# A change to a kernel

A Trainium2 kernel in raw Bass for eight cores. Each change is traced through the code before it is run; then its result is given, and at the end why.

## The inputs

From the reference program:

~~~python
D_MODEL = 2048
BATCH = 8
SEQ = 2048
DEPTH = 1
MIX_WIDTH = D_MODEL
POOL_WIDTH = D_MODEL // 2
POOL_WINDOWS = (2, 4, 8, 16)
POOL_GROUP = POOL_WIDTH // len(POOL_WINDOWS)
RET_WIDTH = MIX_WIDTH - POOL_WIDTH
RET_HEADS = 4
RET_HEAD_DIM = RET_WIDTH // RET_HEADS
RET_CHUNK = 128
ROPE_BASE = 10000.0
D_FF = -(-8 * D_MODEL // (3 * 256)) * 256
IN_WIDTH = POOL_WIDTH + 4 * RET_WIDTH
N_MOD = 6
EPS = 1e-6
kernel_name = 'hybrid_pool_retention_encoder_block'
def setup_inputs(seed: int = 0) -> dict:
    key = jax.random.key(seed)
    ks = jax.random.split(key, 20)
    f32 = jnp.float32
    L = DEPTH
    def nrm(k, shape, fan_in):
        return jax.random.normal(k, shape, f32) * (fan_in ** -0.5)
    base = np.log(-np.log(1.0 - 2.0 ** (-5.0 - np.arange(RET_HEADS)))).astype(np.float32)
    return {
        'x': jax.random.normal(ks[0], (BATCH, SEQ, D_MODEL), f32),
        'c': jax.random.normal(ks[1], (BATCH, D_MODEL), f32),
        'w_ada': nrm(ks[2], (L, D_MODEL, N_MOD * D_MODEL), D_MODEL),
        'b_ada': 0.02 * jax.random.normal(ks[3], (L, N_MOD * D_MODEL), f32),
        'norm1_g': 1.0 + 0.02 * jax.random.normal(ks[4], (L, D_MODEL), f32),
        'w_in': nrm(ks[5], (L, D_MODEL, IN_WIDTH), D_MODEL),
        'pool_w': nrm(ks[6], (L, len(POOL_WINDOWS), POOL_GROUP, POOL_GROUP), POOL_GROUP),
        'pool_scale': 1.0 + 0.02 * jax.random.normal(ks[7], (L, POOL_WIDTH), f32),
        'ret_decay_fwd': jnp.asarray(base)[None, :] + 0.05 * jax.random.normal(ks[8], (L, RET_HEADS), f32),
        'ret_decay_bwd': jnp.asarray(base)[None, :] + 0.05 * jax.random.normal(ks[9], (L, RET_HEADS), f32),
        'w_out': nrm(ks[10], (L, MIX_WIDTH, D_MODEL), MIX_WIDTH),
        'norm2_g': 1.0 + 0.02 * jax.random.normal(ks[11], (L, D_MODEL), f32),
        'w_gate': nrm(ks[12], (L, D_MODEL, D_FF), D_MODEL),
        'w_up': nrm(ks[13], (L, D_MODEL, D_FF), D_MODEL),
        'w_down': nrm(ks[14], (L, D_FF, D_MODEL), D_FF),
        'final_g': 1.0 + 0.02 * jax.random.normal(ks[15], (D_MODEL,), f32),
    }
~~~

## The kernel

This version passes the check below. Parts that the changes do not touch are left out, as marked.

~~~python
import numpy as np
import concourse.bass as bass
import concourse.mybir as mybir
from concourse.bass_utils import run_bass_kernel_spmd
F32 = mybir.dt.float32
BF16 = mybir.dt.bfloat16
U8 = mybir.dt.uint8
ALU = mybir.AluOpType
AF = mybir.ActivationFunctionType
AX = mybir.AxisListType
S = 2048
D = 2048
KC = 16
DFF = 5632
NFC = 44
NCH = 16
NH = 4
DH = 256
EPS = 1e-6
NCORES = 8
NDS = 6
NJP = NFC // 2
LN16 = -2.772588722239781
class Tally:
    def __init__(self, nc):
        self.nc = nc
        self.handle = {}
        self.count = {}
        self.value = {}
        self.final = False
    def sem(self, name):
        if name not in self.handle:
            self.handle[name] = self.nc.alloc_semaphore(name)
        return self.handle[name]
    def done(self, name, *event, by=1):
        h = self.sem(name)
        self.count[name] = self.count.get(name, 0) + by
        if event:
            if self.final:
                assert self.value[event] == (name, self.count[name]), event
            else:
                assert event not in self.value, event
                self.value[event] = (name, self.count[name])
        return h, by
    def landed(self, name, *event):
        return self.done(name, *event, by=16)
    def at(self, *event):
        if not self.final:
            return None, 1
        name, v = self.value[event]
        return self.handle[name], v
class Waits:
    def __init__(self, e):
        self.e = e
        self.top = {}
    def wait_ge(self, sem, v):
        if self.top.get(id(sem), 0) < v:
            self.top[id(sem)] = v
            self.e.wait_ge(sem, v)
class Count:
    def wait_ge(self, *a, **k):
        return self
    then_inc = matmul = transpose = activation = tensor_copy = tensor_tensor = tensor_scalar = wait_ge
    scalar_tensor_tensor = reciprocal = reduce_sum = memset = dma_start = wait_ge
class Arena:
    def __init__(self, nc, nbytes):
        self.t = nc.alloc_sbuf_tensor("arena", [128, nbytes], U8)
        self.n = nbytes
        self.off = 0
    def take(self, n):
        o = self.off
        self.off += (n + 63) // 64 * 64
        assert self.off <= self.n, f"SBUF arena overflow {self.off}>{self.n}"
        return o
    def at(self, off, shape, dtype, parts=128):
        esz = 2 if dtype == BF16 else 4
        ne = int(np.prod(shape))
        assert off + ne * esz <= self.n
        ap = self.t[0:parts, off:off + ne * esz].bitcast(dtype)
        if len(shape) == 2:
            ap = ap.rearrange("p (a b) -> p a b", b=shape[1])
        elif len(shape) == 3:
            ap = ap.rearrange("p (a b c) -> p a b c", b=shape[1], c=shape[2])
        return ap
    def alloc(self, shape, dtype, parts=128):
        esz = 2 if dtype == BF16 else 4
        return self.at(self.take(int(np.prod(shape)) * esz), shape, dtype, parts)
def v256(ap):
    return ap.rearrange("p (a b) -> p a b", b=256)
def v512(ap):
    return ap.rearrange("p (a b) -> p a b", b=512)
WIN_ORDER = [("p", 3), ("p", 2), ("p", 1), ("p", 0)] + [(c, h) for h in range(NH) for c in ("k", "v", "q", "g")]
WIN_BASE = {"p": 0, "q": 1024, "k": 2048, "v": 3072, "g": 4096}
WIN_SLOT = ["W0", "W1", "A0", "W1", "A0", "W0", "W1", "A0", "W0", "W1", "A0", "W0", "W1", "A0", "W0", "W1", "A0", "W0", "W1", "A0"]
SHIFT_SLOT = ["W2", "A1", "KVa", "KVb", "W2", "A1", "KVa", "W2"]
LANES = [(v, col) for v in (3, 4, 2) for col in range(KC)]
WO_ORDER = (0, 1, 3, 2, 4, 5, 6, 7)
GU_SEQ = [(0, 0), (0, 2), (0, 3), (1, 0), (1, 2), (1, 3), (0, 1), (1, 1)] + [(jp, tt) for jp in range(2, NJP) for tt in range(4)]
class Plan:
    def __init__(self):
        self.steps = []
        self.freed = {b: None for b in range(8)}
        self.ngrp = 0
        self.grp_of = {}
        self.v_grp = {}
        self.g_grp = {}
        self.rope_of = {}
        self.s32_of = {}
        self.slab_end = {}
        self.tile_end = {}
        self.late = []
        self.kdt_used = {}
        self.cast_of = {}
        self.ns32 = 0
        self.nrope = 0
        self.ncs = 0
        self.nlane = 0
        self.nada = 0
        self.nwin = 0
        self.nstg = 0
        self.stat_used = {}
        self.nstat = 0
        self.opening()
        self.pools()
        self.heads()
        self.outproj()
        self.gateup()
        self.down()
    def add(self, *step):
        self.steps.append(step)
    def bank(self, b, *emptied_by):
        prior, self.freed[b] = self.freed[b], emptied_by
        return prior
    def stat(self, *used_by):
        s_ = self.nstat % 16
        self.nstat += 1
        prior, self.stat_used[s_] = self.stat_used.get(s_), used_by
        return s_, prior
    def grp(self, key, tile):
        g = self.ngrp
        self.ngrp += 1
        self.slab_end[key] = ("grp", g)
        self.tile_end[tile] = ("grp", g)
        return g, g % 3, self.bank(g % 3, "ev", g)
    def mod_slab(self, v, cb, bank):
        self.add("mod", v, cb, bank, self.bank(bank, "modT", v) if cb == 0 else None)
    def ada_load(self):
        if self.nada < 8:
            self.add("adaload", self.nada)
            self.nada += 1
    def lane_load(self):
        if self.nlane < len(LANES):
            self.add("laneload", self.nlane)
            self.nlane += 1
    def mod_jobs(self):
        for cb in range(8):
            self.mod_slab(0, cb, 3)
            if cb != 3:
                self.ada_load()
            yield
        for i in range(len(LANES)):
            self.add("laneA", i)
            yield
            self.add("laneB", i)
            self.lane_load()
            yield
    def mod_step(self):
        if self.nmod < 8 + 2 * len(LANES):
            next(self.jobs)
            self.nmod += 1
    def xload(self, m):
        self.add("xload", m)
    def norm(self, m):
        self.add("nrm", m, *self.stat("xn", m))
    def xtr(self, m):
        if m < NCH:
            self.add("xtr", m, self.bank(4, "hT", m, 0), self.bank(5, "hT", m, 1))
    def norm_ahead(self, m):
        if m < NCH:
            self.norm(m)
            if m + 4 < NCH:
                self.xload(m + 4)
    def prefetch(self, upto):
        while self.nwin < min(upto, len(WIN_ORDER)):
            self.add("winload", self.nwin)
            self.nwin += 1
    def pool_group(self, gi, fc, tt):
        g, b, fr = self.grp(("p", gi), tt)
        self.grp_of["p", gi, fc, tt] = g
        self.add("pgrp", gi, fc, tt, g, b, fr)
    def pool_win(self, gi, fc):
        for part in range(max(1, gi) if gi != 1 else 2):
            self.add("pwin", gi, fc, part)
            yield
    def pool_lin(self, gi):
        for tt in range(4):
            k = self.nstg
            self.nstg += 1
            bk = [4 + (2 * (k + 1) + dc) % 4 for dc in range(2)]
            self.add("plin", gi, tt, k, bk, [self.bank(bk[dc], "plev", gi, tt, dc) for dc in range(2)])
            yield
    def tables(self):
        self.add("tab0")
        for h in range(NH):
            for item in range(5):
                self.add("tab", h, item)
                yield
    def opening(self):
        self.add("init")
        for cb in range(8):
# ... lines 211 to 223 left out
        self.nmod = 0
# ... lines 225 to 230 left out
        after = {0: (4,), 1: (5,), 2: (6, 7)}
# ... lines 232 to 253 left out
    def pools(self):
        tabs = self.tables()
        self.prefetch(4)
        for _ in range(4):
            self.mod_step()
        def stream_a():
            yield from self.pool_win(3, 1)
            yield from self.pool_lin(3)
            self.add("pwload", 1)
            yield from self.pool_win(2, 0)
            yield from self.pool_win(2, 1)
            yield from self.pool_lin(2)
            self.add("pwload", 0)
        sa_ = stream_a()
        order = [(1, fc, tt) for fc in range(2) for tt in range(4)] + [(0, fc, tt) for tt in range(4) for fc in range(2)]
        for i, (gi, fc, tt) in enumerate(order):
            if i % 2 == 1 and self.nmod < 8:
                self.mod_step()
            if i == 3:
                self.add("cload")
            self.pool_group(gi, fc, tt)
            next(sa_, None)
            if tt % 2 == 0:
# ... lines 277 to 286 left out
        for _ in sa_:
# ... lines 288 to 290 left out
        self.pool_tile_end = dict(self.tile_end)
        for tt in range(4):
            self.add("shift", tt)
        self.add("cact")
        for _ in range(3):
            self.lane_load()
    def cs_load(self):
        if self.ncs < 8 * NH:
            self.add("csload", self.ncs)
        self.ncs += 1
    def rope(self, c, h):
        for tt in range(4):
            i = self.nrope
            self.nrope += 1
            self.rope_of[i] = (c, h, tt)
            self.add("ropeA", c, h, tt, i, *self.grp((c, h), tt))
            yield
            self.add("ropeB", c, h, tt, i, *self.grp((c, h), tt))
            self.cs_load()
            yield
    def vals(self, h):
        for n2 in range(NCH // 2):
            g = self.grp(("v", h), n2 // 2)
            self.v_grp[h, n2] = g[0]
            self.add("vgrp", h, n2, *g)
            yield
    def gates(self, h):
        for tt in range(4):
            for fc in range(2):
                g = self.grp(("g", h), tt)
                self.g_grp[h, tt] = g[0]
                self.add("ggrp", h, tt, fc, *g)
                yield
    def flush(self):
        while self.late:
            self.add(*self.late.pop(0))
    def k_tr(self, h, ns_, dirn):
        j = (ns_[0] // 2) % 2
        self.add("ktr", h, ns_, dirn, self.bank(7, "kdt", h, dirn, ns_[-1]), self.kdt_used.get(j))
        for n in ns_:
            self.cast_of[h, dirn, n, "kdt"] = ("kdt", h, dirn, ns_[-1])
    def k_delta(self, h, n, dirn, first, bank):
        i = self.ns32
        self.ns32 += 1
        self.s32_of[i] = (h, dirn, n)
        self.add("kdelta", h, n, dirn, first, bank, i, self.cast_of[h, dirn, n, "kdt"], self.bank(bank, "S", i))
        self.kdt_used[(n // 2) % 2] = ("kdmm", h, dirn, n)
        self.late.append(("kcast", h, n, dirn, i))
    def bchain(self, h):
        prev = None
        for pr in [(14, 15), (12, 13), (10, 11), (8, 9), (6, 7), (4, 5), (2, 3), (1,), None]:
            if prev is not None:
                for q_, n in enumerate(sorted(prev, reverse=True)):
                    self.k_delta(h, n, "b", n == NCH - 1, 6 - q_)
            if pr is not None:
                self.k_tr(h, pr, "b")
                prev = pr
            else:
                self.k_tr(h, (0, 1), "f")
            yield
# ... lines 351 to 367 left out
    def alternate(self, ga, gb, lead=0, on_first=None):
        for _ in range(lead):
            next(ga)
            yield
        live = [gb, ga] if lead else [ga, gb]
        while live:
            for g in list(live):
                for _ in range(2):
                    try:
                        next(g)
                    except StopIteration:
                        live.remove(g)
                        if on_first is not None and len(live) == 1:
                            on_first()
                        break
                    yield
    def produce(self, gen, cons, rate):
        acc = 0.0
        while True:
            self.flush()
            try:
                next(gen)
            except StopIteration:
                return
            self.rounds += 1
            if (self.nmod - 8) * 108 < (self.rounds - 17) * 96:
                self.mod_step()
            acc += rate
            while acc >= 1.0:
                acc -= 1.0
                next(cons, None)
    def heads(self):
        def stream_b():
            for gi in (1, 0):
                yield from self.pool_win(gi, 0)
                yield from self.pool_win(gi, 1)
                for _ in range(2):
                    yield
                yield from self.pool_lin(gi)
        def both(a, b):
            for g in (a, b):
                for _ in g:
                    yield
        self.rounds = 0
# ... lines 412 to 424 left out
            self.produce(self.alternate(self.rope("q", h), self.gates(h), 4, lambda p_=pos: self.prefetch(p_ + 6)),
                         both(self.bchain(h), self.ocons), 0.8125)
            pos += 4
        while self.nmod < 8 + 2 * len(LANES):
            self.mod_step()
        self.add("a2")
    def outproj(self):
        self.live = True
        def out_round():
            if not self.live:
                return
            self.flush()
            if next(self.ocons, "end") == "end":
                self.live = False
        for i in WO_ORDER:
            self.add("woload", i)
        self.add("ctload", 0)
        self.add("x1load", 0)
        self.add("ctload", 1)
        self.add("x1load", 1)
        self.add("bcast", 2, [(0, self.bank(0, "bc", 2, 0)), (1, self.bank(1, "bc", 2, 1)),
                              (0, self.bank(0, "bc", 2, 2)), (1, self.bank(1, "bc", 2, 3))])
        out_round()
        while self.qdone < 0:
            out_round()
        late = None
        k = 0
        direct = False
        self.direct = {}
        for m in range(NCH):
            for db in range(4):
                self.flush()
                self.add("wout", m, db, k, k % 3, self.bank(k % 3, "wo", m, db))
                k += 1
                if late is not None and db == 0:
                    self.add("n2late", m - 1, late)
                    late = None
                if m > 0 and db in (1, 3):
                    if db == 1:
                        direct = not self.live and m - 1 >= 8
                    self.norm2_b(m - 1, db // 2, 3, direct)
                elif self.live:
                    out_round()
                    if m + 1 < NCH:
                        while self.qdone < m + 1:
                            out_round()
            s_, prior = self.stat("xn2", m)
            self.add("n2", m, s_, prior)
            late = s_
            if m + 2 < NCH:
                self.add("x1load", m + 2)
            if m % 2 == 1 and m // 2 + 2 < 8:
                self.add("ctload", m // 2 + 2)
            if m in (13, 14):
                self.add("preload", m - 13)
            if m == 7:
                assert not self.live
                self.add("h2load", 0)
        self.add("h2load", 1)
        self.add("n2late", NCH - 1, late)
    def norm2_b(self, m, half, b, direct):
        self.direct[m] = direct
        self.add("n2tr", m, half, b, direct, self.bank(b, "h2e", m, half))
    def ring_load(self, kind, key):
        k = len(self.ring)
        self.ring.append(key)
        self.add("ringload", k, kind, key)
        return k
# ... lines 493 to 496 left out
        def lanes():
            for cb in range(8):
                k = self.ring_load("ada", ("ada5", cb))
                for t_ in range(2):
                    self.add("glane", 2 * cb + t_, k, t_)
                    self.ring_end[k] = ("modT", 5, 2 * cb + t_)
                    yield
# ... lines 504 to 568 left out
def build_nc():
    nc = bass.Bass("TRN2", target_bir_lowering=False)
    def din(name, shape, dt=F32):
        return nc.dram_tensor(name, shape, dt, kind="ExternalInput").ap()
    x = din("x", [S, D])
    cT = din("cT", [128, KC])
    crow = din("crow", [D])
    w_ada = din("w_ada", [48, 128, 4096])
    b_ada = din("b_ada", [128, 6 * KC])
# ... lines 578 to 592 left out
    out = nc.dram_tensor("out", [S, D], F32, kind="ExternalOutput").ap()
    catT = nc.dram_tensor("catT", [8, 128, KC - 2, 256], BF16).ap()
    wsc = nc.dram_tensor("wsc", [4 * NDS, 128, 4096], BF16).ap()
    x1d = nc.dram_tensor("x1d", [S, D], F32).ap()
    h2d = nc.dram_tensor("h2d", [NCH, 128, KC * 128], BF16).ap()
    actd = nc.dram_tensor("actd", [4, 128, NFC * 512], BF16).ap()
    ar = Arena(nc, 207 * 1024)
    PS = [nc.alloc_psum_tensor(f"ps{i}", [128, 512], F32) for i in range(8)]
    PSB = [p[:, :].bitcast(BF16) for p in PS]
# ... lines 602 to 610 left out
    cact = ar.alloc((KC,), BF16)
    bT = ar.alloc((6, KC), F32)
    modT = ar.alloc((6, KC), F32)
# ... lines 614 to 622 left out
    o_W = [ar.take(8192) for _ in range(3)]
    o_X = ar.take(16384)
    o_hT = ar.take(65536)
    o_KV0 = ar.take(16384)
    o_CS = ar.take(8192)
# ... lines 628 to 635 left out
    L = S + 16
    LB = (L * 4 + 63) // 64 * 64
# ... lines 638 to 643 left out
    slab = {n_: ar.at(o_, (4096,), BF16) for n_, o_ in slab_at.items()}
    SC1 = [ar.at(o_, (4096,), BF16) for o_ in o_up + [o_sa, o_sb, o_po, o_W[2]]]
    c_bc = ar.at(o_X + 12288, (D,), BF16)
    junk = c_bc
    xh = [ar.at(o_X + i * 4096, (D,), BF16) for i in range(3)]
    hT = [ar.at(o_hT + t * 16384, (KC, 512), BF16) for t in range(4)]
    xt = [ar.at(o_, (D,), F32) for o_ in (o_KV0, o_KV0 + 8192, o_CS, o_RT)]
    c_in = ar.at(o_KV0 + 8192, (D,), F32)
    upad = [ar.at(o_, (L,), F32) for o_ in o_up]
    sa, sb = ar.at(o_sa, (L,), F32), ar.at(o_sb, (L,), F32)
    pooledT = ar.at(o_po, (2, S), BF16)
    stg = [ar.at(o_stg + i * 2048, (2, 2, 256), BF16) for i in range(2)]
    pw = [ar.at(o_pw + i * 1024, (2, 256), BF16) for i in range(2)]
    lane = [ar.at(o_, (2048,), BF16) for o_ in (o_W[2], o_W[2] + 4096, o_X + 8192)]
    kT = [ar.at(o_, (2, S), BF16) for o_ in (o_KV0, o_KV1)]
    vtok = [ar.at(o_ + 8192, (NCH, DH), BF16) for o_ in (o_KV0, o_KV1)]
    csb = [ar.at(o_CS + i * 4096, (2, 512), F32) for i in range(2)]
# ... lines 661 to 673 left out
    rstg = [ar.at(o_MISC + 11776 + i * 1024, (2, 256), BF16) for i in range(3)]
    assert o_MISC + 11776 + 3072 <= o_KV1
    b1 = modT[:, 0, :]
    wo = [ar.at(o_, (4096,), BF16) for o_ in (o_W[0], o_W[2], o_W[1], o_KV0 + 8192, o_CS, o_hT, o_hT + 8192, o_hT + 16384)]
    o_x1 = o_hT + 3 * 8192
    x1 = [ar.at(o_x1 + i * 8192, (D,), F32) for i in range(3)]
    g1_bc = ar.at(o_hT + 6 * 8192, (D,), F32)
# ... lines 681 to 699 left out
    plan = Plan()
    T = Tally(nc)
    done, landed, at = T.done, T.landed, T.at
    g_last = plan.slab_end["g", NH - 1]
    def st(s_, i):
        return stat[:, 4 * s_ + i:4 * s_ + i + 1]
    def nslab(jg):
        return min(8, NFC - jg * 8)
    def gu_slab(which, ld):
        return v256(pre[which] if ld is None else wo[ld[which] % 5])
    def tensor(e):
        w = Waits(e)
        def group(key, g, b, fr, fc, tt):
            if fr:
                w.wait_ge(*at(*fr))
            w.wait_ge(*at("win", *key))
            sl = v256(slab[WIN_SLOT[WIN_ORDER.index(key)]])
            for kc in range(KC):
                ins = e.matmul(PS[b][:, :], lhsT=sl[:, kc, fc * 128:(fc + 1) * 128], rhs=hT[tt][:, kc, :],
                               start=(kc == 0), stop=(kc == KC - 1))
            ins.then_inc(*done("pe", "grp", g))
        def shifted(tt):
            w.wait_ge(*at("sh", tt, 14))
            w.wait_ge(*at("sh", tt, 15))
        for kind, *a in plan.steps:
            if kind == "mod":
                v, cb, b, fr = a
                w.wait_ge(*at("cact1"))
                w.wait_ge(*at("ada", v, cb))
                if fr:
                    w.wait_ge(*at(*fr))
                sl = v256(SC1[cb] if v == 1 else slab[SHIFT_SLOT[cb]])
                for i in range(2):
                    for kc in range(KC):
                        ins = e.matmul(PS[b][:, 2 * cb + i:2 * cb + i + 1], lhsT=sl[:, kc, i * 128:(i + 1) * 128], rhs=cact[:, kc:kc + 1],
                                       start=(kc == 0), stop=(kc == KC - 1))
                ins.then_inc(*done("pe", "modmm", v, cb))
            elif kind == "xtr":
                m, *frs = a
# ... lines 739 to 815 left out
            elif kind == "outmm":
# ... lines 817 to 829 left out
                for i, (l_, r_) in enumerate(terms):
                    ins = e.matmul(PS[5][:, 0:256], lhsT=l_, rhs=r_, start=(i == 0), stop=(i == len(terms) - 1))
                ins.then_inc(*done("pe", "omm", h, n))
            elif kind == "outtr":
                h, n, fr = a
# ... lines 835 to 839 left out
                ins.then_inc(*done("pe", "otr", h, n))
            elif kind == "bcast":
                v, banks = a
                w.wait_ge(*at("modT", v, KC - 1))
                for q_, (b, fr) in enumerate(banks):
                    w.wait_ge(*at(*fr))
                    for i in range(4):
# ... lines 847 to 850 left out
            elif kind == "wout":
                m, db, k, b, fr = a
                mo = (m % 2) * 128
                w.wait_ge(*at("wo", db * 2))
                w.wait_ge(*at("wo", db * 2 + 1))
                w.wait_ge(*at("ct", m // 2))
                w.wait_ge(*at("ot", NH - 1, m))
                w.wait_ge(*at(*fr))
                for kc in range(KC):
# ... lines 860 to 915 left out
    def scalar(e):
        w = Waits(e)
        for kind, *a in plan.steps:
# ... lines 919 to 953 left out
            elif kind == "tab0":
                w.wait_ge(*at("dec"))
                e.activation(out=lg, in_=dec_sb, func=AF.Exp).then_inc(*done("act", "lg0"))
                w.wait_ge(*at("lg"))
                e.activation(out=cdec, in_=lg, func=AF.Exp, scale=128.0).then_inc(*done("act", "cdec"))
            elif kind == "tab":
                h, item = a
# ... lines 961 to 966 left out
                else:
                    o, i_ = kd[:, 4 * (item - 3) + h:4 * (item - 3) + h + 1], tm[:, 0:1]
                e.activation(out=o, in_=i_, func=AF.Exp).then_inc(*done("act", "tab", h, item))
            elif kind == "cact":
                w.wait_ge(*at("cin"))
                w.wait_ge(*at("modmm", 0, 7))
                e.activation(out=c_bc, in_=c_in, func=AF.Silu).then_inc(*done("act", "cbc"))
            elif kind == "shift":
                t, = a
                w.wait_ge(*at("modT", 0))
                w.wait_ge(*at(*plan.pool_tile_end[t]))
                for kc in range(2, KC, 3):
                    e.activation(out=hT[t][:, kc, :], in_=hT[t][:, kc, :], func=AF.Identity, bias=b1[:, kc:kc + 1]).then_inc(*done("act", "sh", t, kc))
            elif kind == "vgrp":
                h, n2, g, b, _ = a
                w.wait_ge(*at("grp", g))
                if h >= 2:
                    w.wait_ge(*at("omm", h - 2, NCH - 1))
                elif h == 0:
                    w.wait_ge(*at("cbc"))
                e.activation(out=vtok[h % 2][:, n2 * 2:n2 * 2 + 2, :], in_=PS[b][:, :].rearrange("p (a b) -> p a b", b=256),
                             func=AF.Copy).then_inc(*done("act", "ev", g))
            elif kind == "ggrp":
                h, tt, fc, g, b, _ = a
# ... lines 991 to 993 left out
                else:
                    w.wait_ge(*at("ot", h - 1, NCH - 1))
                e.activation(out=sgT[:, fc, tt * 512:(tt + 1) * 512], in_=PS[b][:, :], func=AF.Silu).then_inc(*done("act", "ev", g))
            elif kind == "ktr":
                h, ns_, dirn, _, used = a
                w.wait_ge(*at("ktr", h, dirn, ns_[-1]))
                w.wait_ge(*at("tab", NH - 1, 4))
                w.wait_ge(*at("pooled", 1, 1))
                if used:
# ... lines 1003 to 1022 left out
            elif kind == "outmm":
# ... lines 1024 to 1032 left out
                w.wait_ge(*at("oss", h, n))
                e.activation(out=st(s_, 1), in_=st(s_, 0), func=AF.Sqrt, scale=1.0 / DH, bias=epsb).then_inc(*done("act", "osd", h, n))
            elif kind == "outnorm":
                h, n, s_ = a
                w.wait_ge(*at("ors", h, n))
                e.activation(out=retn[n % 2], in_=PS[5][:, 0:256], func=AF.Copy, scale=st(s_, 2)).then_inc(*done("act", "retn", h, n))
            elif kind == "bcast":
                v, banks = a
                w.wait_ge(*at(*g_last))
                for q_, (b, _) in enumerate(banks):
                    w.wait_ge(*at("bcmm", v, q_))
                    e.activation(out=g1_bc[:, q_ * 512:(q_ + 1) * 512], in_=PS[b][:, :], func=AF.Copy).then_inc(*done("act", "bc", v, q_))
            elif kind == "n2":
                m, s_, prior = a
                w.wait_ge(*at("x1f", m, 3))
                if prior:
                    w.wait_ge(*at(*prior))
                w.wait_ge(*at("modT", *LANES[-1]))
                e.activation(out=junk, in_=x1[m % 3], func=AF.Square, accum_out=st(s_, 0)).then_inc(*done("act", "n2ss", m))
                w.wait_ge(*at("n2ss", m))
                e.activation(out=st(s_, 1), in_=st(s_, 0), func=AF.Sqrt, scale=1.0 / D, bias=epsb).then_inc(*done("act", "n2sd", m))
            elif kind == "n2tr":
                m, half, b, direct, _ = a
                if half == 0:
                    w.wait_ge(*at("a2"))
                    w.wait_ge(*at("n2tr", m, 0))
                    if direct:
                        w.wait_ge(*at("ot", NH - 1, NCH - 1))
                    elif m > 0:
                        w.wait_ge(*at("h2st", m - 1))
# ... lines 1063 to 1069 left out
            elif kind == "cact4":
                w.wait_ge(*at("cin4"))
                e.activation(out=c_bc, in_=c_in4, func=AF.Silu).then_inc(*done("act", "cbc4"))
            elif kind == "gu":
                q_, jp, tt, ld, sl = a
# ... lines 1075 to 1093 left out
    def vector(e):
        w = Waits(e)
        def lane_half(fl, i, half):
            sl = slice(half * 1024, half * 1024 + 1024)
            return e.scalar_tensor_tensor(out=fl[:, sl], in0=fl[:, sl], scalar=1.0, in1=c_bc[:, sl], op0=ALU.mult, op1=ALU.mult,
                                          accum_out=macc[:, i % 2, half:half + 1])
        def lane_sum(v, col, i):
            return e.scalar_tensor_tensor(out=modT[:, v, col:col + 1], in0=macc[:, i % 2, 0:1], scalar=macc[:, i % 2, 1:2],
                                          in1=bT[:, v, col:col + 1], op0=ALU.add, op1=ALU.add)
        def pool_part(gi, fc, part):
# ... lines 1104 to 1120 left out
            if part == (0, 1, 1, 2)[gi]:
# ... lines 1122 to 1128 left out
                for sd, c0 in ((0, 8), (1, S)):
                    ev = etmp[:, sd * 8:sd * 8 + 8]
                    e.tensor_tensor(out=ev, in0=cu[:, c0:c0 + 8], in1=edge_sb[:, gi, sd, :], op=ALU.mult).then_inc(*done("dve", "edged", gi, fc, sd))
                    w.wait_ge(*at("edged", gi, fc, sd))
                    e.tensor_tensor(out=po[:, c0 - 8:c0], in0=ev, in1=up[:, c0:c0 + 8],
                                    op=ALU.subtract).then_inc(*(done("dve", "pooled", gi, fc) if sd else done("dve")))
        for kind, *a in plan.steps:
# ... lines 1136 to 1139 left out
            elif kind == "mod":
                v, cb, b, _ = a
                if cb == 7:
                    w.wait_ge(*at("modmm", v, 7))
                    w.wait_ge(*at("bias"))
                    e.tensor_tensor(out=modT[:, v, :], in0=PS[b][:, 0:KC], in1=bT[:, v, :], op=ALU.add).then_inc(*done("dve", "modT", v))
            elif kind == "nrm":
                m, s_, _ = a
                w.wait_ge(*at("xsd", m))
# ... lines 1149 to 1202 left out
            elif kind == "shift":
                t, = a
                w.wait_ge(*at("modT", 0))
                w.wait_ge(*at(*plan.pool_tile_end[t]))
                for kc in range(KC):
                    if kc % 3 != 2:
                        e.tensor_scalar(out=hT[t][:, kc, :], in0=hT[t][:, kc, :], scalar1=b1[:, kc:kc + 1], scalar2=None,
                                        op0=ALU.add).then_inc(*done("dve", "sh", t, kc))
            elif kind == "laneA":
                i, = a
                w.wait_ge(*at("cbc"))
                w.wait_ge(*at("lane", i))
                if i >= 2:
                    w.wait_ge(*at("modT", *LANES[i - 2]))
                lane_half(lane[i % 3], i, 0).then_inc(*done("dve", "lane0", i))
            elif kind == "laneB":
                i, = a
                lane_half(lane[i % 3], i, 1).then_inc(*done("dve", "lane1", i))
                w.wait_ge(*at("lane1", i))
                lane_sum(*LANES[i], i).then_inc(*done("dve", "modT", *LANES[i]))
            elif kind == "ropeA":
                c, h, tt, i, g, b, _ = a
                w.wait_ge(*at("grp", g))
                w.wait_ge(*at("cs", i))
                if i == 0:
                    w.wait_ge(*at("tab", NH - 1, 4))
                else:
                    w.wait_ge(*at("roped", *plan.rope_of[i - 1]))
                e.tensor_tensor(out=rt[0], in0=PS[b][:, :], in1=csb[i % 2][:, 0, :], op=ALU.mult).then_inc(*done("dve"))
                e.tensor_tensor(out=rt[1], in0=PS[b][:, :], in1=csb[i % 2][:, 1, :], op=ALU.mult).then_inc(*done("dve", "ev", g))
# ... lines 1233 to 1280 left out
            elif kind == "outtr":
                h, n, _ = a
                ns = slice(n * 128, (n + 1) * 128)
                w.wait_ge(*at("otr", h, n))
                w.wait_ge(*at("ev", plan.g_grp[h, n // 4]))
                r4 = (n // 2) % 3
                if h == NH - 1:
# ... lines 1288 to 1296 left out
                e.tensor_tensor(out=dst, in0=PSB[3][:, 0:256].rearrange("p (a b) -> p a b", b=128), in1=sgT[:, :, ns],
                                op=ALU.mult).then_inc(*done("dve", "ot", h, n))
            elif kind == "a2":
                w.wait_ge(*at("modT", 4, KC - 1))
                w.wait_ge(*at("g2n"))
                e.scalar_tensor_tensor(out=a2, in0=modT[:, 4, :], scalar=1.0, in1=g2n_sb, op0=ALU.add, op1=ALU.mult).then_inc(*done("dve", "a2"))
            elif kind == "wout":
                m, db, k, b, _ = a
# ... lines 1305 to 1308 left out
                if k >= 2:
                    w.wait_ge(*at("x1f", (k - 2) // 4, (k - 2) % 4))
                e.tensor_tensor(out=tmpA[k % 2], in0=PS[b][:, :], in1=g1_bc[:, ds_], op=ALU.mult).then_inc(*done("dve", "wo", m, db))
                w.wait_ge(*at("wo", m, db))
                e.tensor_tensor(out=x1[m % 3][:, ds_], in0=x1[m % 3][:, ds_], in1=tmpA[k % 2], op=ALU.add).then_inc(*done("dve", "x1f", m, db))
            elif kind == "n2late":
# ... lines 1315 to 1388 left out
    def gpsimd(e):
        w = Waits(e)
        for kind, *a in plan.steps:
# ... lines 1392 to 1394 left out
            elif kind == "adaload":
                cb, = a
                n_ = SHIFT_SLOT[cb]
                if cb in (0, 4, 7):
                    w.wait_ge(*at("modmm", 1, 7) if cb == 0 else at("modmm", 0, 0 if cb == 4 else 4))
                elif cb == 1:
                    w.wait_ge(*at("xT", 14, 1))
                    w.wait_ge(*at("xsd", 15))
                elif cb == 5:
                    w.wait_ge(*at("modmm", 0, 1))
                elif cb == 6:
                    w.wait_ge(*at("modmm", 0, 2))
                else:
                    w.wait_ge(*at("xn", 12 if cb == 2 else 13))
                e.dma_start(out=slab[n_], in_=w_ada[cb]).then_inc(*landed("d" + n_, "ada", 0, cb))
            elif kind == "laneload":
                i, = a
                v, col = LANES[i]
                if i >= 3:
                    w.wait_ge(*at("lane1", i - 3))
                else:
                    w.wait_ge(*at("modmm", 0, 7))
                e.dma_start(out=lane[i % 3], in_=w_ada[v * 8 + col // 2][:, (col % 2) * 2048:(col % 2) * 2048 + 2048]).then_inc(*landed(f"dln{i % 3}", "lane", i))
            elif kind == "winload":
                i, = a
                n_ = WIN_SLOT[i]
                same = [j for j in range(i) if WIN_SLOT[j] == n_]
                if same:
                    w.wait_ge(*at(*plan.slab_end[WIN_ORDER[same[-1]]]))
                elif n_ == "A0":
                    w.wait_ge(*at("xT", NCH - 1, 1))
                c, h = WIN_ORDER[i]
                e.dma_start(out=slab[n_], in_=w_in[(WIN_BASE[c] + h * 256) // 256]).then_inc(*landed("d" + n_, "win", c, h))
            elif kind == "pwload":
                gi, = a
                if gi < 2:
                    w.wait_ge(*at("plmm", gi + 2, 3, 1))
                e.dma_start(out=pw[gi % 2], in_=pool_w[gi].rearrange("(cc p) d -> p cc d", p=128)).then_inc(*landed(f"dpw{gi % 2}", "pw", gi))
            elif kind == "woload":
                i, = a
                if i in (0, 2):
                    w.wait_ge(*at(*plan.slab_end["v" if i == 0 else "q", NH - 1]))
                elif i == 1:
                    w.wait_ge(*at("modT", *LANES[-1]))
                elif i == 3:
                    w.wait_ge(*at("omm", 2, NCH - 1))
                elif i == 4:
                    w.wait_ge(*at("roped", "q", NH - 1, 3))
                else:
                    w.wait_ge(*at(*g_last))
                e.dma_start(out=wo[i], in_=w_out[i]).then_inc(*landed(f"dwo{i}", "wo", i))
            elif kind == "preload":
                i, = a
# ... lines 1448 to 1483 left out
    def sync(e):
        w = Waits(e)
        for kind, *a in plan.steps:
# ... lines 1487 to 1509 left out
                for th in range(2):
                    ins = e.dma_start(out=catT[2 * tt + th][:, gi * 2:gi * 2 + 2, :], in_=stg[k % 2][:, th])
                    ins.then_inc(*(landed(f"dstg{k % 2}", "pst", k) if th else landed(f"dstg{k % 2}")))
            elif kind == "cload":
                w.wait_ge(*at("modmm", 0, 3))
                e.dma_start(out=c_in, in_=crow.partition_broadcast(128)).then_inc(*landed("dcin", "cin"))
            elif kind == "csload":
                i, = a
                if i < 2:
                    w.wait_ge(*at("tabin", NH - 1, 4))
                else:
                    w.wait_ge(*at("roped", *plan.rope_of[i - 2]))
                e.dma_start(out=csb[i % 2].rearrange("p a b -> p (a b)"), in_=cs[i % 4]).then_inc(*landed(f"dcs{i % 2}", "cs", i))
            elif kind == "outtr":
# ... lines 1524 to 1616 left out
        def _(e):
            tensor(e)
        @blk.scalar
        def _(e):
            scalar(e)
        @blk.vector
        def _(e):
            vector(e)
        @blk.gpsimd
        def _(e):
            gpsimd(e)
        @blk.sync
        def _(e):
            sync(e)
# ... lines 1631 to 1654 left out
    return cs, cm, edge.reshape(128, 64), np.eye(128, dtype=np.float32)
_NC_CACHE = {}
def kernel(x, c, w_ada, b_ada, norm1_g, w_in, pool_w, pool_scale, ret_decay_fwd, ret_decay_bwd,
# ... lines 1658 to 1661 left out
    pp = lambda v: np.ascontiguousarray(v.reshape(-1, 128).T)
    tiles = lambda w, n: np.ascontiguousarray(w.reshape(KC, 128, -1, n).transpose(2, 1, 0, 3)).reshape(-1, 128, KC * n)
    wo = f(w_out)[0].reshape(2, 8, 128, 4, 512).transpose(3, 0, 2, 1, 4)
    wd = f(w_down)[0].reshape(NFC, 128, 4, 512).transpose(2, 1, 0, 3)
    wa = f(w_ada)[0]
    lanes = wa[:, 4096:].reshape(D, 32, 2, 128).transpose(1, 3, 2, 0).reshape(32, 128, 4096)
    shared = {
        "w_ada": np.concatenate([tiles(np.ascontiguousarray(wa[:, :4096]), 256), lanes], axis=0), "b_ada": pp(f(b_ada)[0]),
        "g1n": pp(f(norm1_g)[0]), "g2n": pp(f(norm2_g)[0]), "fg": f(final_g),
        "w_in": tiles(f(w_in)[0], 256), "pool_w": f(pool_w)[0], "pscale": pp(f(pool_scale)[0]),
        "decay": np.ascontiguousarray(np.broadcast_to(
# ... lines 1673 to 1691 left out
~~~

## The check

Each version is built for the chip and then run in the instruction-level simulator with its race detector on. The run must end, and the outputs must be finite and agree with the reference within bounds. A version can fail by a data race, a semaphore race, a deadlock, NaN or inf, wrong values, a read of memory that it has not written, or a refusal by the build. The simulator fills memory that was never written with NaN and refuses most reads of bytes that still belong to an earlier tile.

## Change 1, to the kernel above

~~~diff
--- before.py
+++ after.py
@@ -93,8 +93,8 @@
 WIN_BASE = {"p": 0, "q": 1024, "k": 2048, "v": 3072, "g": 4096}
 WIN_SLOT = ["W0", "W1", "A0", "W1", "A0", "W0", "W1", "A0", "W0", "W1", "A0", "W0", "W1", "A0", "W0", "W1", "A0", "W0", "W1", "A0"]
 SHIFT_SLOT = ["W2", "A1", "KVa", "KVb", "W2", "A1", "KVa", "W2"]
-LANES = [(v, col) for v in (3, 4, 2) for col in range(KC)]
-WO_ORDER = (0, 1, 3, 2, 4, 5, 6, 7)
+MODS = [(v, cb) for v in (3, 4, 2) for cb in range(8)]
+MOD_SLOT = ["W2", "A1"]
 GU_SEQ = [(0, 0), (0, 2), (0, 3), (1, 0), (1, 2), (1, 3), (0, 1), (1, 1)] + [(jp, tt) for jp in range(2, NJP) for tt in range(4)]
 class Plan:
     def __init__(self):
@@ -114,7 +114,7 @@
         self.ns32 = 0
         self.nrope = 0
         self.ncs = 0
-        self.nlane = 0
+        self.nslab = 0
         self.nada = 0
         self.nwin = 0
         self.nstg = 0
@@ -143,29 +143,29 @@
         self.tile_end[tile] = ("grp", g)
         return g, g % 3, self.bank(g % 3, "ev", g)
     def mod_slab(self, v, cb, bank):
-        self.add("mod", v, cb, bank, self.bank(bank, "modT", v) if cb == 0 else None)
+        self.add("mod", v, cb, bank, self.freed[bank])
+        if cb == 7:
+            self.freed[bank] = ("modT", v)
     def ada_load(self):
         if self.nada < 8:
             self.add("adaload", self.nada)
             self.nada += 1
-    def lane_load(self):
-        if self.nlane < len(LANES):
-            self.add("laneload", self.nlane)
-            self.nlane += 1
+    def slab_load(self):
+        if self.nslab < len(MODS):
+            self.add("modload", self.nslab)
+            self.nslab += 1
     def mod_jobs(self):
         for cb in range(8):
             self.mod_slab(0, cb, 3)
             if cb != 3:
                 self.ada_load()
             yield
-        for i in range(len(LANES)):
-            self.add("laneA", i)
-            yield
-            self.add("laneB", i)
-            self.lane_load()
+        for v, cb in MODS:
+            self.mod_slab(v, cb, 3)
+            self.slab_load()
             yield
     def mod_step(self):
-        if self.nmod < 8 + 2 * len(LANES):
+        if self.nmod < 8 + len(MODS):
             next(self.jobs)
             self.nmod += 1
     def xload(self, m):
@@ -269,8 +269,6 @@
         for i, (gi, fc, tt) in enumerate(order):
             if i % 2 == 1 and self.nmod < 8:
                 self.mod_step()
-            if i == 3:
-                self.add("cload")
             self.pool_group(gi, fc, tt)
             next(sa_, None)
             if tt % 2 == 0:
@@ -291,9 +289,8 @@
         self.pool_tile_end = dict(self.tile_end)
         for tt in range(4):
             self.add("shift", tt)
-        self.add("cact")
-        for _ in range(3):
-            self.lane_load()
+        for _ in range(2):
+            self.slab_load()
     def cs_load(self):
         if self.ncs < 8 * NH:
             self.add("csload", self.ncs)
@@ -390,7 +387,7 @@
             except StopIteration:
                 return
             self.rounds += 1
-            if (self.nmod - 8) * 108 < (self.rounds - 17) * 96:
+            if (self.nmod - 8) * 88 < (self.rounds - 17) * 24:
                 self.mod_step()
             acc += rate
             while acc >= 1.0:
@@ -425,7 +422,7 @@
             self.produce(self.alternate(self.rope("q", h), self.gates(h), 4, lambda p_=pos: self.prefetch(p_ + 6)),
                          both(self.bchain(h), self.ocons), 0.8125)
             pos += 4
-        while self.nmod < 8 + 2 * len(LANES):
+        while self.nmod < 8 + len(MODS):
             self.mod_step()
         self.add("a2")
     def outproj(self):
@@ -436,7 +433,7 @@
             self.flush()
             if next(self.ocons, "end") == "end":
                 self.live = False
-        for i in WO_ORDER:
+        for i in range(8):
             self.add("woload", i)
         self.add("ctload", 0)
         self.add("x1load", 0)
@@ -648,13 +645,11 @@
     xh = [ar.at(o_X + i * 4096, (D,), BF16) for i in range(3)]
     hT = [ar.at(o_hT + t * 16384, (KC, 512), BF16) for t in range(4)]
     xt = [ar.at(o_, (D,), F32) for o_ in (o_KV0, o_KV0 + 8192, o_CS, o_RT)]
-    c_in = ar.at(o_KV0 + 8192, (D,), F32)
     upad = [ar.at(o_, (L,), F32) for o_ in o_up]
     sa, sb = ar.at(o_sa, (L,), F32), ar.at(o_sb, (L,), F32)
     pooledT = ar.at(o_po, (2, S), BF16)
     stg = [ar.at(o_stg + i * 2048, (2, 2, 256), BF16) for i in range(2)]
     pw = [ar.at(o_pw + i * 1024, (2, 256), BF16) for i in range(2)]
-    lane = [ar.at(o_, (2048,), BF16) for o_ in (o_W[2], o_W[2] + 4096, o_X + 8192)]
     kT = [ar.at(o_, (2, S), BF16) for o_ in (o_KV0, o_KV1)]
     vtok = [ar.at(o_ + 8192, (NCH, DH), BF16) for o_ in (o_KV0, o_KV1)]
     csb = [ar.at(o_CS + i * 4096, (2, 512), F32) for i in range(2)]
@@ -674,7 +669,7 @@
     rstg = [ar.at(o_MISC + 11776 + i * 1024, (2, 256), BF16) for i in range(3)]
     assert o_MISC + 11776 + 3072 <= o_KV1
     b1 = modT[:, 0, :]
-    wo = [ar.at(o_, (4096,), BF16) for o_ in (o_W[0], o_W[2], o_W[1], o_KV0 + 8192, o_CS, o_hT, o_hT + 8192, o_hT + 16384)]
+    wo = [ar.at(o_, (4096,), BF16) for o_ in (o_KV0 + 8192, o_W[0], o_W[2], o_W[1], o_CS, o_hT, o_hT + 8192, o_hT + 16384)]
     o_x1 = o_hT + 3 * 8192
     x1 = [ar.at(o_x1 + i * 8192, (D,), F32) for i in range(3)]
     g1_bc = ar.at(o_hT + 6 * 8192, (D,), F32)
@@ -728,10 +723,11 @@
                 w.wait_ge(*at("ada", v, cb))
                 if fr:
                     w.wait_ge(*at(*fr))
-                sl = v256(SC1[cb] if v == 1 else slab[SHIFT_SLOT[cb]])
+                sl = v256(SC1[cb] if v == 1 else slab[SHIFT_SLOT[cb] if v == 0 else MOD_SLOT[cb % 2]])
                 for i in range(2):
+                    col = (256 + 16 * v if v > 1 else 0) + 2 * cb + i
                     for kc in range(KC):
-                        ins = e.matmul(PS[b][:, 2 * cb + i:2 * cb + i + 1], lhsT=sl[:, kc, i * 128:(i + 1) * 128], rhs=cact[:, kc:kc + 1],
+                        ins = e.matmul(PS[b][:, col:col + 1], lhsT=sl[:, kc, i * 128:(i + 1) * 128], rhs=cact[:, kc:kc + 1],
                                        start=(kc == 0), stop=(kc == KC - 1))
                 ins.then_inc(*done("pe", "modmm", v, cb))
             elif kind == "xtr":
@@ -840,7 +836,10 @@
                 ins.then_inc(*done("pe", "otr", h, n))
             elif kind == "bcast":
                 v, banks = a
-                w.wait_ge(*at("modT", v, KC - 1))
+                if v == 2:
+                    w.wait_ge(*at("modT", 2))
+                else:
+                    w.wait_ge(*at("modT", 5, KC - 1))
                 for q_, (b, fr) in enumerate(banks):
                     w.wait_ge(*at(*fr))
                     for i in range(4):
@@ -967,10 +966,6 @@
                 else:
                     o, i_ = kd[:, 4 * (item - 3) + h:4 * (item - 3) + h + 1], tm[:, 0:1]
                 e.activation(out=o, in_=i_, func=AF.Exp).then_inc(*done("act", "tab", h, item))
-            elif kind == "cact":
-                w.wait_ge(*at("cin"))
-                w.wait_ge(*at("modmm", 0, 7))
-                e.activation(out=c_bc, in_=c_in, func=AF.Silu).then_inc(*done("act", "cbc"))
             elif kind == "shift":
                 t, = a
                 w.wait_ge(*at("modT", 0))
@@ -982,8 +977,6 @@
                 w.wait_ge(*at("grp", g))
                 if h >= 2:
                     w.wait_ge(*at("omm", h - 2, NCH - 1))
-                elif h == 0:
-                    w.wait_ge(*at("cbc"))
                 e.activation(out=vtok[h % 2][:, n2 * 2:n2 * 2 + 2, :], in_=PS[b][:, :].rearrange("p (a b) -> p a b", b=256),
                              func=AF.Copy).then_inc(*done("act", "ev", g))
             elif kind == "ggrp":
@@ -1047,7 +1040,7 @@
                 w.wait_ge(*at("x1f", m, 3))
                 if prior:
                     w.wait_ge(*at(*prior))
-                w.wait_ge(*at("modT", *LANES[-1]))
+                w.wait_ge(*at("modmm", *MODS[-1]))
                 e.activation(out=junk, in_=x1[m % 3], func=AF.Square, accum_out=st(s_, 0)).then_inc(*done("act", "n2ss", m))
                 w.wait_ge(*at("n2ss", m))
                 e.activation(out=st(s_, 1), in_=st(s_, 0), func=AF.Sqrt, scale=1.0 / D, bias=epsb).then_inc(*done("act", "n2sd", m))
@@ -1055,6 +1048,7 @@
                 m, half, b, direct, _ = a
                 if half == 0:
                     w.wait_ge(*at("a2"))
+                    w.wait_ge(*at("modmm", *MODS[-1]))
                     w.wait_ge(*at("n2tr", m, 0))
                     if direct:
                         w.wait_ge(*at("ot", NH - 1, NCH - 1))
@@ -1142,7 +1136,8 @@
                 if cb == 7:
                     w.wait_ge(*at("modmm", v, 7))
                     w.wait_ge(*at("bias"))
-                    e.tensor_tensor(out=modT[:, v, :], in0=PS[b][:, 0:KC], in1=bT[:, v, :], op=ALU.add).then_inc(*done("dve", "modT", v))
+                    c0 = 256 + 16 * v if v > 1 else 0
+                    e.tensor_tensor(out=modT[:, v, :], in0=PS[b][:, c0:c0 + KC], in1=bT[:, v, :], op=ALU.add).then_inc(*done("dve", "modT", v))
             elif kind == "nrm":
                 m, s_, _ = a
                 w.wait_ge(*at("xsd", m))
@@ -1208,18 +1203,6 @@
                     if kc % 3 != 2:
                         e.tensor_scalar(out=hT[t][:, kc, :], in0=hT[t][:, kc, :], scalar1=b1[:, kc:kc + 1], scalar2=None,
                                         op0=ALU.add).then_inc(*done("dve", "sh", t, kc))
-            elif kind == "laneA":
-                i, = a
-                w.wait_ge(*at("cbc"))
-                w.wait_ge(*at("lane", i))
-                if i >= 2:
-                    w.wait_ge(*at("modT", *LANES[i - 2]))
-                lane_half(lane[i % 3], i, 0).then_inc(*done("dve", "lane0", i))
-            elif kind == "laneB":
-                i, = a
-                lane_half(lane[i % 3], i, 1).then_inc(*done("dve", "lane1", i))
-                w.wait_ge(*at("lane1", i))
-                lane_sum(*LANES[i], i).then_inc(*done("dve", "modT", *LANES[i]))
             elif kind == "ropeA":
                 c, h, tt, i, g, b, _ = a
                 w.wait_ge(*at("grp", g))
@@ -1297,7 +1280,7 @@
                 e.tensor_tensor(out=dst, in0=PSB[3][:, 0:256].rearrange("p (a b) -> p a b", b=128), in1=sgT[:, :, ns],
                                 op=ALU.mult).then_inc(*done("dve", "ot", h, n))
             elif kind == "a2":
-                w.wait_ge(*at("modT", 4, KC - 1))
+                w.wait_ge(*at("modT", 4))
                 w.wait_ge(*at("g2n"))
                 e.scalar_tensor_tensor(out=a2, in0=modT[:, 4, :], scalar=1.0, in1=g2n_sb, op0=ALU.add, op1=ALU.mult).then_inc(*done("dve", "a2"))
             elif kind == "wout":
@@ -1407,14 +1390,14 @@
                 else:
                     w.wait_ge(*at("xn", 12 if cb == 2 else 13))
                 e.dma_start(out=slab[n_], in_=w_ada[cb]).then_inc(*landed("d" + n_, "ada", 0, cb))
-            elif kind == "laneload":
+            elif kind == "modload":
                 i, = a
-                v, col = LANES[i]
-                if i >= 3:
-                    w.wait_ge(*at("lane1", i - 3))
+                v, cb = MODS[i]
+                if i >= 2:
+                    w.wait_ge(*at("modmm", *MODS[i - 2]))
                 else:
                     w.wait_ge(*at("modmm", 0, 7))
-                e.dma_start(out=lane[i % 3], in_=w_ada[v * 8 + col // 2][:, (col % 2) * 2048:(col % 2) * 2048 + 2048]).then_inc(*landed(f"dln{i % 3}", "lane", i))
+                e.dma_start(out=slab[MOD_SLOT[i % 2]], in_=w_ada[v * 8 + cb]).then_inc(*landed("d" + MOD_SLOT[i % 2], "ada", v, cb))
             elif kind == "winload":
                 i, = a
                 n_ = WIN_SLOT[i]
@@ -1432,12 +1415,14 @@
                 e.dma_start(out=pw[gi % 2], in_=pool_w[gi].rearrange("(cc p) d -> p cc d", p=128)).then_inc(*landed(f"dpw{gi % 2}", "pw", gi))
             elif kind == "woload":
                 i, = a
-                if i in (0, 2):
-                    w.wait_ge(*at(*plan.slab_end["v" if i == 0 else "q", NH - 1]))
+                if i == 0:
+                    w.wait_ge(*at("omm", 2, NCH - 1))
                 elif i == 1:
-                    w.wait_ge(*at("modT", *LANES[-1]))
+                    w.wait_ge(*at(*plan.slab_end["v", NH - 1]))
+                elif i == 2:
+                    w.wait_ge(*at("modmm", *MODS[-2]))
                 elif i == 3:
-                    w.wait_ge(*at("omm", 2, NCH - 1))
+                    w.wait_ge(*at(*plan.slab_end["q", NH - 1]))
                 elif i == 4:
                     w.wait_ge(*at("roped", "q", NH - 1, 3))
                 else:
@@ -1510,9 +1495,6 @@
                 for th in range(2):
                     ins = e.dma_start(out=catT[2 * tt + th][:, gi * 2:gi * 2 + 2, :], in_=stg[k % 2][:, th])
                     ins.then_inc(*(landed(f"dstg{k % 2}", "pst", k) if th else landed(f"dstg{k % 2}")))
-            elif kind == "cload":
-                w.wait_ge(*at("modmm", 0, 3))
-                e.dma_start(out=c_in, in_=crow.partition_broadcast(128)).then_inc(*landed("dcin", "cin"))
             elif kind == "csload":
                 i, = a
                 if i < 2:
@@ -1664,9 +1646,9 @@
     wo = f(w_out)[0].reshape(2, 8, 128, 4, 512).transpose(3, 0, 2, 1, 4)
     wd = f(w_down)[0].reshape(NFC, 128, 4, 512).transpose(2, 1, 0, 3)
     wa = f(w_ada)[0]
-    lanes = wa[:, 4096:].reshape(D, 32, 2, 128).transpose(1, 3, 2, 0).reshape(32, 128, 4096)
+    lanes = wa[:, 10240:].reshape(D, 8, 2, 128).transpose(1, 3, 2, 0).reshape(8, 128, 4096)
     shared = {
-        "w_ada": np.concatenate([tiles(np.ascontiguousarray(wa[:, :4096]), 256), lanes], axis=0), "b_ada": pp(f(b_ada)[0]),
+        "w_ada": np.concatenate([tiles(np.ascontiguousarray(wa[:, :10240]), 256), lanes], axis=0), "b_ada": pp(f(b_ada)[0]),
         "g1n": pp(f(norm1_g)[0]), "g2n": pp(f(norm2_g)[0]), "fg": f(final_g),
         "w_in": tiles(f(w_in)[0], 256), "pool_w": f(pool_w)[0], "pscale": pp(f(pool_scale)[0]),
         "decay": np.ascontiguousarray(np.broadcast_to(
~~~

### Trace

1. The diff in order.
   - LANES and WO_ORDER become MODS (24 pairs over v = 3, 4, 2) and MOD_SLOT W2/A1.
   - `nlane` becomes `nslab`. `mod_slab` uses `freed[bank]` and records `modT` only at cb 7. `lane_load` becomes `slab_load`. `mod_jobs` and `mod_step` have 8+24 steps.
   - `cload`, `cact` and the three lane loads go; two slab loads come. The pacing constants are 88 and 24.
   - woload order is 0..7. `c_in` and `lane` go. `wo[0..3]` is permuted.
   - PE `mod` writes bank 3 columns 256+16v+2cb+i.
   - The waits of bcast, vgrp, n2, n2tr, a2 and woload change. Vector laneA/laneB go. The host layout of `w_ada` changes.

2. Host layout. `tiles(wa[:, :10240], 256)` gives 40 blocks, and the rest is 2048 columns in 8 blocks, 48 in all, matching `w_ada [48,128,4096]`. For v=4, cb=7 the index is 39, the last tile. The tail blocks 40..47 serve v=5, where the old index 5*8+cb also pointed. A tile holds [128, KC*256], as `v256` reads it, and column 2cb+i is 128-chunk 2cb+i of modulation v. The values agree.

3. Step counts. `mod_jobs` yields 8+24 times; `mod_step` stops at nmod 32. The first trip in heads is at round 18 (0 < 24), the next at round 21 (88 < 96), and the 24th needs 23*88 = 2024 < 24*(r-17), so r = 102. The final loop in heads picks up any remainder. `slab_load` issues 0 and 1 up front, then i+2 after mod i; the last two calls are cut by the length test. Every mod has its load earlier in the plan.

4. Slab reuse. Load i waits `modmm` of MODS[i-2], the same parity and hence the same slot. Loads 0 and 1 wait `modmm 0 7`, after SHIFT_SLOT's last W2 (cb 7) and A1 (cb 5) uses. On `dW2` and `dA1` each new DMA starts after PE consumed the previous landing, so two increments of 16 are never in flight together among these loads. The Trainium skill warns about a shared DMA semaphore with overlapping transfers; that does not occur here.

5. Does A1 hold something else during the heads? The definition of `slab_at` is left out. adaload for cb 1 waits `xT 14 1` (xh[2], at o_X+8192) and `xsd 15` (the last square, presumably into junk at o_X+12288), so A1 is evidently o_X+8192..16384. The old program kept lane[2] and c_bc there through all the heads, so those bytes cannot have had another user then. junk's next printed writer, `n2`, now waits `modmm` of MODS[-1], index 23, odd, A1. The same wait guards n2tr. `cact4` follows on ScalarE's ordered queue. This overlap is fenced.

6. Removed c_in and cact: who relied on their waits? vgrp at h 0 waited `cbc` because c_in lay on vtok[0], KV0+8192. With c_in gone the old tenant is KVb, read by mod (0,3). vgrp waits `grp g` on the cumulative `pe` counter, and that group follows mod (0,7) in PE program order. The Trainium skill states that matmuls complete in program order, so the read is over. The printed code has no other `cin` or `cbc` wait; glane uses `cbc4` from `cact4`. `cact`, the bf16 column form, has its own arena allocation.

7. Bank 3. outtr's evacuation reads `PSB[3][:, 0:256]`, bf16, which is fp32 columns 0..127. The new sums sit at 304..319 (v=3), 320..335 (v=4) and 288..303 (v=2), inside 512. Each column's 16 matmuls run uninterrupted in one step, so a transpose clearing the bank's bits between steps cannot break a sum. Only bits are cleared, not data, by the Trainium skill's PSUM page; the columns already finished survive until cb 7.

8. Can PE write bank 3 while VectorE reads it? Different columns would still collide. Every mod step waits `freed[3]`, the latest reader registered: after an outtr presumably `("ot", h, n)`, since outtr carries an `fr`, though the registering line is left out. Mods at cb 0..6 have no reader. At cb 7 `freed[3] = ("modT", v)`, so the following outtr, or mod (next v, 0), waits the vector add. Two adjacent mods without outtr simply repeat a met wait. Both directions are covered. norm2_b later takes bank 3 through `bank`, inheriting the last reader.

9. A cycle? PE's mod waits an `ot` whose step is earlier on VectorE, and a load earlier on GpSimd. VectorE's add at cb 7 waits PE's mod of the same step. GpSimd could stall a modload behind a winload: with the rope-led q/g phase, `prefetch(p+6)` fires when rope q ends; for h=0 (p=4) it loads up to index 9, slot W1, last held by q0 (index 6); index 8, slot W0, was held by v0 (index 5). Both are finished groups earlier in the plan. The k/v phase prefetch is left out, but its unchanged lines already stood ahead of lane loads that VectorE needed. No forward edge is seen.

10. wo remap. wo[0] is KV0+8192 (vtok[0]), waiting `omm 2 15`, the last head of even parity. wo[1] is W0: index 17 is v3, slot W0, waited. wo[2] is W2: MODS[-2] is index 22, even, W2. wo[3] is W1: index 18 is q3, waited. wo[4] is CS, unchanged. Each address has its own releasing event. The ring uses `wo[k % 5]`; the five addresses are the same set, so index-keyed releases still match; its wait lines are left out.

11. Remaining readers. bcast for v 2 waits `modT 2`; for 5 the lane form stays. a2 waits `modT 4`. modT 3 is written earlier on the same `dve` counter than `a2`, so n2tr's `a2` wait covers it. The add at cb 7 has one PSUM input and one SBUF input, legal for VectorE. `mod_slab` dropping the cb 0 registration matters only if another user enters that bank mid-run; for v=0 bank 3 has none in pools, since groups take 0..2 and plin 4..7.

12. Weighing: no fault follows from the printed lines. The riskiest access is the PE write of columns 288..335 in bank 3 between VectorE reads of outtr; `w.wait_ge(*at(*fr))` on every slab and the `modT` registration at cb 7 close it. What remains is in hidden lines on bank 3, opening and the ring. The forecast is a pass.

Verdict before the run: it passes the check (chance of passing: 82 in 100).

### Result

The version passed the check. It also gave the right result on a Trainium2 chip.

## Why change 1 passed

A near version failed with a data race:

~~~text
PsumBankConflict: PSUM bank conflict (core 0): DVE READ(ps3) and the earlier PE WRITE(ps3) both use PSUM bank 3, partitions 0-31, and nothing orders them: the earlier instruction is PE instruction #2210 and engine DVE is only synchronized with PE instructions through #2190.
Prior Instruction I-2428 :  PE Matmult out=[dt.float32@ps3_set+312:[[512, 128], [1, 1]]] in=[dt.bfloat16@arena_set+611:[[105984, 128], [1, 1]], dt.bfloat16@arena_set+10464:[[105984, 128], [1, 128]]] start_tensor_calc=False stop_tensor_calc=False tile_size=(128, 128) tile_position=(0, 0) 
[cut]
~~~

From that version to this one:

~~~diff
--- before.py
+++ after.py
@@ -144,5 +144,7 @@
         return g, g % 3, self.bank(g % 3, "ev", g)
     def mod_slab(self, v, cb, bank):
-        self.add("mod", v, cb, bank, self.bank(bank, "modT", v) if cb == 0 else None)
+        self.add("mod", v, cb, bank, self.freed[bank])
+        if cb == 7:
+            self.freed[bank] = ("modT", v)
     def ada_load(self):
         if self.nada < 8:
@@ -160,5 +162,5 @@
             yield
         for v, cb in MODS:
-            self.add("mod", v, cb, 3, None)
+            self.mod_slab(v, cb, 3)
             self.slab_load()
             yield
~~~

The easiest break was PSUM bank 3. Slabs for v = 3, 4, 2 now write it while the retention heads are also using it through `PSB[3]`. Disjoint columns (288..335 against 0..127) do not help: the Trainium skill's PSUM page says engines collide by bank and 32-partition quadrant, not by address. The deciding rule comes from that page and from the message.

What keeps it right is `self.add("mod", v, cb, bank, self.freed[bank])`: every slab waits for the bank's last registered reader. At cb 7 `self.freed[bank] = ("modT", v)` makes the next user wait for the add.

The near version issued these slabs with `self.add("mod", v, cb, 3, None)`, so PE waited for `cact1` and the slab's load but for no reader of the bank. Its message shows this: the PE write at `ps3_set+312` is 256 + 48 + 8, so v = 3, cb = 4, i = 0. DVE was synchronized only through PE #2190, and the write is #2210. The DVE read is not named. It is likely `outtr`'s evacuation, whose wait for `otr` covers PE only up to that chunk's own transposes; the v = 3 add waits for `modmm` of cb 7 and so would cover #2210.

Registering at cb 7 matters too: keeping the cb 0 form would make an interposed `outtr` wait for an add that needs PE slabs planned later, a cycle (not run).

The trace in hindsight. The decision came in step 8, which asked whether PE can write bank 3 during a VectorE read and closed it with `freed[3]` on every slab and `modT` at cb 7; step 7 had recounted the columns. Step 5 placed A1 by inference, step 8 presumed the `outtr` registration, and steps 9 and 10 left the k/v prefetch and the ring's waits unread. The pass is consistent with all of these on the simulated schedule, and the chip gave the right result.

To carry over. When matmul sums move into a PSUM bank that another phase evacuates mid-run, between the write steps, check that every write step, not just the first, waits for the bank's last reader, and that the new reader is registered only once all its producing slabs are planned.
